# A change to a kernel

A Trainium2 kernel in raw Bass. Each change is traced through the code before it is run; then its result is given, and at the end why.

## The inputs

From the reference program:

~~~python
D_MODEL = 1024
BATCH = 1
SEQ = 512
DEPTH = 1
CHUNK = 64
D_CONV = 1024
CONV_WIDTH = 3
HEAD_DIM = 64
N_HEADS = 16
D_ATT = N_HEADS * HEAD_DIM
Q_BLOCK = 128
N_GROUPS = 4
EXPERTS_PER_GROUP = 8
N_EXPERTS = N_GROUPS * EXPERTS_PER_GROUP
TOP_K = 2
D_EXPERT = 512
MOE_BLOCK = 256
EPS = 1e-6
SPLITS = (D_CONV, D_CONV, D_CONV, D_ATT, D_ATT, D_ATT, N_HEADS, D_MODEL, D_MODEL)
D_IN_PROJ = sum(SPLITS)
DEPTH_2 = 2
RMS_EPS = 1e-6
M_HEADS = 4
M_HEAD_DIM = D_MODEL // 4
M_WIDTH = M_HEADS * M_HEAD_DIM
CONV_K = 4
P_GROUPS = 4
P_WINDOWS = (2, 4, 8, 16)
P_GROUP_DIM = D_MODEL // 4
P_WIDTH = P_GROUPS * P_GROUP_DIM
A_IN = 3 * M_WIDTH + 2 * M_HEADS + 2 * P_WIDTH
A_OUT_IN = M_WIDTH + P_WIDTH
C_HEADS = 8
QK_NOPE = 128
QK_ROPE = 64
QK_HEAD = QK_NOPE + QK_ROPE
V_HEAD = 128
Q_LORA = 384
KV_LORA = 256
C_WIDTH = C_HEADS * V_HEAD
C_IN = Q_LORA + KV_LORA + QK_ROPE + C_WIDTH
ROPE_THETA = 10000.0
N_A = (DEPTH_2 + 1) // 2
N_C = DEPTH_2 // 2
_drawn_inputs = setup_inputs
def setup_inputs(seed=0):
    out = dict(first_inputs(seed))
    for name, value in second_inputs(seed + 1).items():
        if name != "x":
            out[name + "_2"] = value
    return out
def setup_inputs(seed=0):
    import zlib
    import numpy as np
    out = dict(_drawn_inputs(seed))
    spreads = {}
    factors = {'conv_b': 3.604,
     'a_norm_g_2': 2.745,
     'a_conv_b_2': 4.515,
     'a_head_norm_g_2': 7.774,
     'a_skip_2': 8.0,
     'c_norm_g_2': 8.0,
     'c_q_norm_g_2': 8.0,
     'c_kv_norm_g_2': 8.0,
     'c_qn_g_2': 8.0,
     'c_kn_g_2': 8.0}
    for name, (base, spread) in spreads.items():
        noise = np.random.default_rng([zlib.crc32(name.encode()), seed]).standard_normal(out[name].shape)
        drawn = base * np.exp(spread * noise) if base else spread * noise
        out[name] = __import__('jax').numpy.asarray(drawn.astype(out[name].dtype))
    for name, factor in factors.items():
        out[name] = (out[name] * factor).astype(out[name].dtype)
    return out
~~~

## The kernel

This version passes the check below. Parts that the changes do not touch are left out, as marked.

~~~python
from contextlib import ExitStack
import numpy as np
import concourse.bass as bass
from concourse import mybir
F32 = mybir.dt.float32
F32R = mybir.dt.float32r
BF16 = mybir.dt.bfloat16
I32 = mybir.dt.int32
ALU = mybir.AluOpType
ACT = mybir.ActivationFunctionType
AX_X = mybir.AxisListType.X
P = 128
SEQ = 512
D = 1024
TT = SEQ // P
KC = D // P
EPS = 1e-6
# ... lines 18 to 20 left out
NE = NG * EPG
FE = 512
FC = FE // P
CAP = 64
DEPTH = 3
TOPK = 2
OVF = SEQ * TOPK // CAP - 1
NBLK = NE + OVF + 1
MH, MD = 4, 256
# ... lines 30 to 43 left out
BASE = 16512
# ... lines 45 to 51 stand in the diff
C_ID, C_UP, C_ONE, C_CAUSAL, C_CAUSALT, C_BLOCK, C_IOTA, C_INVF, C_RCNT, C_BACK, C_ROW, C_SPARE, C_END = (
    0, 128, 256, 384, 512, 640, 768, 832, 864, 928, 936, 944, 945)
VECS = ["norm_mix_g", "conv_w0", "conv_w1", "conv_w2", "conv_b", "norm_ffn_g", "a_norm_g", "a_conv_w0",
# ... lines 55 to 76 left out
    rows = np.arange(TOPK)[:, None] * SEQ + np.arange(TT)[None, :] * P
# ... lines 78 to 88 left out
    n, steps, before = H1 * TT, [], ("qk", 0)
    after = {("qk", j): ("qk", j + 1) if j == 6 else ("gatt", j // 2) if j % 2 else ("v1", (j + 1) // 2) for j in range(1, 7)}
# ... lines 91 to 127 left out
def outputs_in_order():
# ... lines 129 to 136 left out
    o += [("mix_out", 0, t) for t in range(TT)] + [("h2T", 0, t) for t in range(TT)]
# ... lines 138 to 145 stand in the diff
        if h < MH:
# ... lines 147 to 167 left out
def banks_of(order):
    beside = {key for _, _, done, _, _, _ in head_steps() for key in done}
    used, place, turn, dense = [0] * 8, {}, 0, 0
    for key in order:
# ... lines 172 to 179 left out
        elif key[0] in ("h2T", "x4T"):
# ... lines 181 to 185 left out
        elif key[0] == "z3":
            b = 4 + key[2]
        elif key[0] == "cT":
# ... lines 189 to 194 stand in the diff
        else:
# ... lines 196 to 200 left out
def build_kernel(nc, t):
    with ExitStack() as ctx:
        def at(name, shape, dt, offset):
            return nc.alloc_sbuf_tensor_at(name, shape, dt, offset=offset)
        def big(name, i, dt=F32, shape=(P, KC, SEQ), extra=0):
            return at(name, list(shape), dt, A0 + i * BIG + extra)
        sems = {}
        def sem(name):
            if name not in sems:
# ... lines 210 to 218 stand in the diff
        place = [MISC]
        def misc(name, shape, dt):
            size = int(np.prod(shape[1:])) * (2 if dt == BF16 else 4)
# ... lines 222 to 232 left out
        ssq = misc("ssq", [P, 16], F32)
        ssum = misc("ssum", [P, 8], F32)
        r_fin = misc("r_fin", [P, TT], F32)
        var = misc("var", [P, 16], F32)
        root = misc("root", [P, 16], F32)
        rstd = misc("rstd", [P, 16], F32)
        newton = misc("newton", [P, 16], F32)
# ... lines 240 to 242 left out
        tok_w = misc("tok_w", [P, 2, TT], F32)
# ... lines 244 to 250 left out
        mark = misc("mark", [P, 8], F32)
        T0 = place[0]
        assert T0 + 12 * 2048 <= 229344, T0 + 12 * 2048
        def temp(name, i, shape=(P, 512), dt=F32, extra=0):
            return at(name, list(shape), dt, T0 + i * 2048 + extra)
        ident = const[:, C_ID:C_UP]
        def vcol(name, j):
            i = VECS.index(name) * KC + j
            return vec[:, i:i + 1]
        x_tok = big("x_tok", 2, shape=(P, TT, D))
        hT_hi = [big("h1T_hi", 0, F32R), big("h2T_hi", 0, F32R), big("h3T_hi", 4, F32R)]
        hT_lo = [big("h1T_lo", 1, F32R), big("h2T_lo", 1, F32R), big("h3T_lo", 6, F32R)]
# ... lines 263 to 272 left out
        x1_tok = big("x1_tok", 6, shape=(P, TT, D))
# ... lines 274 to 287 left out
        junk2 = big("junk2", 5, shape=(P, D))
        g_ffn = temp("g_ffn", 2, (P, D))
        xg = at("xg", [2 * CAP, D], F32, BASE + 2 * BIG)
        ys = [at(f"ys{p}", [CAP, D], F32, BASE + 2 * BIG + 8192 + 4096 * p) for p in range(2)]
# ... lines 292 to 294 left out
        hT = [temp(f"hT{p}", 6, (P, FC, CAP), extra=1024 * p) for p in range(2)]
# ... lines 296 to 302 stand in the diff
        les2 = temp("les2", 2, (P, TT, EPG), extra=256)
        cand = temp("cand", 2, (P, TT, EPG), extra=512)
        one1 = temp("one1", 2, (P, TT, EPG), extra=768)
# ... lines 306 to 317 left out
        blocks = temp("blocks", 8, (P, 8 + NE), extra=1280)
        slot_p, slot_q = (temp(n, 11, (CAP, 2), extra=512 + 32 * i) for i, n in enumerate(("slot_p", "slot_q")))
        starts_e = temp("starts_e", 9, (P, TOPK * TT, NE))
# ... lines 321 to 327 stand in the diff
        xcT_hi, xcT_lo = big("xcT_hi", 4, F32R), big("xcT_lo", 5, F32R)
        v2 = big("v2", 7, shape=(P, TT, MH, MD + 2))
        hm_tok = big("hm_tok", 6, shape=(P, TT, MH, MD))
# ... lines 331 to 339 left out
        g_i, g_x, g_abs, g_e, g_l, g_one, g_m = (temp(f"g_{n}", 5 + i, (MH, 512)) for i, n in enumerate("ixaelom"))
# ... lines 341 to 382 left out
        pT3_t = [temp("pT3_t0", 5, (P, TT, P)), temp("pT3_t1", 8, (P, TT, P)), big("pT3_t2", 2, shape=(P, TT, P), extra=8192)]
        nb3 = temp("nb3", 7, (P, 8), extra=1024)
        x3_dram = nc.dram_tensor("x3_dram", (SEQ, D), F32).ap()
# ... lines 386 to 391 stand in the diff
        slices = []
        slice_no = {}
# ... lines 394 to 396 left out
        def cols_of(w, a, n):
            return w.rearrange("(c p) n -> p c n", p=P)[:, :, a:a + n]
        half_turn, half_count = {}, [0]
        def add_wide(name, n, src, parts, cols):
            for b in range(parts // 4):
                add_slice((name, n, b), src[:, 4 * b:4 * b + 4, :], 4, cols)
                if b < parts // 4 - 1:
                    half_count[0] += 1
                    half_turn[(name, n, b)] = half_count[0]
# ... lines 406 to 424 left out
        for s in range(4):
            add_slice(("att_out", s), cols_of(t["w_att_out"], 256 * s, 256), KC, 256)
        for n in range(2):
# ... lines 428 to 439 stand in the diff
        for n, name in ((0, "zm"), (1, "xp"), (2, "zp")):
            for s in range(4):
                add_slice((name, s), cols_of(a_in, 2 * D + 8 + n * D + 256 * s, 256), KC, 256)
# ... lines 443 to 456 left out
        n_slices = len(slices)
# ... lines 458 to 471 left out
        order = outputs_in_order()
        results = sem("results")
        drained = [sem(f"drained{b}") for b in range(8)]
        place_of = banks_of(order)
        def bank_of(key):
            return bank[place_of[key][0]]
        def open_bank(pe, key):
            b, n = place_of[key]
            if n >= 1:
                pe.wait_ge(drained[b], n)
            return bank[b]
        def until_made(eng, key):
            eng.wait_ge(results, order[key] + 1)
            return bank_of(key)
        def until_taken(eng, key):
            b, n = place_of[key]
            eng.wait_ge(drained[b], n + 1)
        def took(ins, key):
            return ins.then_inc(drained[place_of[key][0]], 1)
# ... lines 491 to 508 left out
        hi_made = sem("hi_made")
        ssq_made, var_made, root_made, normed = sem("ssq_made"), sem("var_made"), sem("root_made"), sem("normed")
# ... lines 511 to 513 left out
        h2_stored, x3_stored = sem("h2_stored"), sem("x3_stored")
# ... lines 515 to 521 left out
        silu_made, gated_made, h_turned, h_copied = (sem(n) for n in ("silu_made", "gated_made", "h_turned", "h_copied"))
        left_done, right_done, y_made = sem("left_done"), sem("right_done"), sem("y_made")
        turn = sem("turn")
        moe_done, gfin_loaded = sem("moe_done"), sem("gfin_loaded")
# ... lines 526 to 529 left out
        block = ctx.enter_context(nc.Block())
        def over_values(eng):
# ... lines 532 to 538 stand in the diff
        def _(sp):
            def load_slice(n):
                src, _, _ = slices[n]
                if n >= RINGS and n not in range(slices1, slices1 + RINGS):
                    key = last_of[n - RINGS]
                    if key[0] == "half":
                        sp.wait_ge(sem("half_used"), key[1])
                    else:
                        sp.wait_ge(results, order[key] + 1)
# ... lines 548 to 570 left out
            for n in range(slices1):
                if n == slice_no[("conv_out", 0)]:
# ... lines 573 to 578 stand in the diff
                    sp.wait_ge(sem("gain_row_made"), 16)
                    sp.dma_start(g_ffn[:, :], gain_dram.rearrange("d o -> o d").to_broadcast([P, D])).then_inc(sem("g_ffn_loaded"), 16)
# ... lines 581 to 586 left out
            sp.wait_ge(results, order[("mix_out", 1, TT - 1)] + 1)
            load_gate(1)
            load_up(1)
            sp.wait_ge(results, order[("logits", 0)] + 1)
# ... lines 591 to 593 left out
            sp.wait_ge(h2_stored, 16 * TT)
# ... lines 595 to 600 stand in the diff
                load_down(e)
# ... lines 602 to 606 left out
            with sp.If(count > 0):
                with sp.Fori(0, OVF) as i:
                    with sp.If(count > i):
# ... lines 610 to 612 left out
                        sp.dma_start(ring_up[0][:, :, :], up_src(e)).then_inc(sem("ovf_up"), 16)
# ... lines 614 to 625 stand in the diff
                if n == first3:
                    until_taken(sp, ("zp", KC - 1))
                    sp.wait_ge(x3_stored, 16 * TT)
                    sp.dma_start(x4_tok[:, :, :], tok_view(x3_dram)).then_inc(sem("x3_back"), 16)
                    for k, g in enumerate(("c_qn_rope_g", "c_kn_rope_g")):
                        sp.dma_start(gr[:, k, :], t[g].unsqueeze(0).to_broadcast([P, ROPE])).then_inc(sem("gr_loaded"), 16)
# ... lines 632 to 638 left out
        def _(pool):
            steps = [0]
            def step(ins):
                steps[0] += 1
                ins.then_inc(pool_step, 1)
                pool.wait_ge(pool_step, steps[0])
# ... lines 645 to 699 left out
            with pool.If(count > 0):
                with pool.Fori(0, OVF) as i:
                    with pool.If(count > i):
# ... lines 703 to 706 left out
                        pool.sem_inc(turn, 1)
# ... lines 708 to 720 stand in the diff
                        nc.gpsimd.tensor_copy(put_row[1][:, :], put_row[0][:, :]).then_inc(sem("ovf_free"), 1)
# ... lines 722 to 733 left out
            for h in range(CH):
                p, own, other = h % 2, half_rows(h % 2), half_rows(1 - h % 2)
                if h >= 2:
                    pool.wait_ge(results, order[("S3", TT * (h - 2) + TT - 1)] + 1)
# ... lines 738 to 748 left out
        def _(act):
            steps, his, ssqs, roots, vars_ = [0], [0], [0], [0], [0]
            def step(ins):
                steps[0] += 1
                ins.then_inc(act_step, 1)
                act.wait_ge(act_step, steps[0])
            def copy(out, in_, scale=1.0):
                return nc.scalar.activation(out, in_, ACT.Copy, scale=scale)
            def split(n, end):
                if n >= end:
                    return
                act.wait_ge(w_landed[n % RINGS], landings(n))
                if first_gained <= n < end_gained:
                    for c, gain in enumerate(gains_of(n)):
                        ins = copy(ring_view(w_hi, n)[:, c, :], ring_view(raw, n)[:, c, :], gain)
                    ins.then_inc(w_hi_made, 1)
                else:
                    copy(ring_view(w_hi, n), ring_view(raw, n)).then_inc(w_hi_made, 1)
            def split_wide(name, n, parts, end):
                for b in range(parts // 4):
                    split(slice_no[(name, n, b)] + 2, end)
                    if b < parts // 4 - 1:
                        act.wait_ge(sem("half_used"), half_turn[(name, n, b)])
            def evict_hi(key, hi, scale=1.0):
                src = until_made(act, key)
                copy(hi, src[:, :], scale).then_inc(hi_made, 1)
            def squares(src, out, col):
                if ssqs[0]:
# ... lines 777 to 786 stand in the diff
            act.wait_ge(sem("mark_set"), 1)
            step(nc.scalar.activation(mark[:, 3:4], mark[:, 5:6], ACT.Sqrt))
# ... lines 789 to 791 left out
            def right_scaled(r, dst, src, at_=0):
                act.wait_ge(sem(f"factors_made{r}"), 1)
                for tt in range(TT):
                    copy(dst[:, tt, D // 2:], src[:, tt, D // 2:], rstd[:, at_ + tt:at_ + tt + 1]).then_inc(sem(f"right_scaled{r}"), 1)
# ... lines 796 to 934 left out
            for tt in range(TT):
                act.wait_ge(sem("h2_rows"), tt + 1)
                nc.scalar.dma_start(h2_dram[tt * P:(tt + 1) * P, :], h2g[:, tt, :]).then_inc(h2_stored, 16)
            act.wait_ge(sem("router_e1"), 1)
            nc.scalar.activation(eg[:, :, :], cand_g[:, :, :], ACT.Exp).then_inc(sem("router_e2"), 1)
            act.wait_ge(sem("router_e3"), 1)
            nc.scalar.activation(sm[:, 6, 0:4], sm[:, 5, 0:4], ACT.Exp).then_inc(sem("router_e4"), 1)
# ... lines 942 to 946 left out
            def y_rows(e):
# ... lines 948 to 950 left out
                copy(ys[e % 2][:, 0:512], y_bank(e)[0:CAP, :])
# ... lines 952 to 959 stand in the diff
                    with act.If(count > i):
                        act.wait_ge(sem("ovf_gate_made"), i + 1)
# ... lines 962 to 990 stand in the diff
# ... lines 991 to 993 left out
            for j in range(KC):
# ... lines 995 to 997 left out
                if j % 2 == 0:
# ... lines 999 to 1029 stand in the diff
                    took(copy(dst[:, j, :], src[:, :], scale), (name, j))
# ... lines 1031 to 1114 left out
                act.wait_ge(sem("half_used"), half_turn[("w_out2", 1, b)])
# ... lines 1116 to 1216 left out
        def _(pe):
            def parts3(out, sh, sl, mh, ml, start, stop):
                pe.matmul(out, sh, mh, start=start, stop=False)
                pe.matmul(out, sh, ml, start=False, stop=False)
                return pe.matmul(out, sl, mh, start=False, stop=stop)
            def weights(n):
                pe.wait_ge(w_hi_made, splits_before(n + 1))
                pe.wait_ge(w_lo_made, splits_before(n + 1))
                return ring_view(w_hi, n), ring_view(w_lo, n)
            def feature_major(name, s, key, xh, xl, ready=None):
                wh, wl = weights(slice_no[(name, s)])
                for a in range(2):
                    k = key(2 * s + a)
                    out = open_bank(pe, k)
                    for c in range(KC):
                        if ready and s == 0 and a == 0:
                            ready(c)
                        ins = parts3(out[:, :], wh[:, c, a * P:(a + 1) * P], wl[:, c, a * P:(a + 1) * P],
                                     xh[:, c, :], xl[:, c, :], c == 0, c == KC - 1)
                    ins.then_inc(results, 1)
# ... lines 1237 to 1272 left out
                            ins.then_inc(sem("half_used"), 1)
            def chunk_taken(name, *rest):
                return lambda c: until_taken(pe, (name, *rest, c))
# ... lines 1276 to 1282 left out
            def transposes(key, pieces):
                out = open_bank(pe, key)
                at_ = 0
                for src, n in pieces:
                    ins = pe.transpose(out[0:src.shape[-1], at_:at_ + n], src, ident)
                    at_ += n
                ins.then_inc(results, 1)
            def idle_turns(out, n):
                for _ in range(n):
                    pe.transpose(out[:, 0:P], ident, ident)
            def scaled_turn(r, key, src):
                for j in range(KC):
                    if j == 0:
                        pe.wait_ge(sem(f"left_scaled{r}"), TT)
                    if j == KC // 2:
                        pe.wait_ge(sem(f"right_scaled{r}"), TT)
                    transposes((*key, j), [(src[:, tt, j * P:(j + 1) * P], P) for tt in range(TT)])
# ... lines 1300 to 1426 left out
            ins.then_inc(results, 1)
# ... lines 1428 to 1433 left out
            ins.then_inc(results, 1)
# ... lines 1435 to 1437 left out
            def turn_pair(c):
# ... lines 1439 to 1445 stand in the diff
            def up_product(out, w, x, done):
# ... lines 1447 to 1505 left out
            with pe.If(count > 0):
                with pe.Fori(0, OVF) as i:
                    with pe.If(count > i):
# ... lines 1509 to 1513 left out
                        up_product(bank[2], ring_gate[0], xT, sem("ovf_gate_made"))
                        pe.wait_ge(sem("ovf_up"), i * 16 + 16)
                        up_product(bank[4], ring_up[0], xT, sem("ovf_up_made"))
                        pe.wait_ge(sem("ovf_hx"), i + 1)
# ... lines 1518 to 1542 stand in the diff
                for tp in range(2):
                    out = open_bank(pe, ("v2", h, tp))
                    for a in range(2):
                        tk = slice((2 * tp + a) * P, (2 * tp + a + 1) * P)
# ... lines 1547 to 1549 left out
                    ins.then_inc(results, 1)
            pe.wait_ge(sem("xc_lo"), KC)
            pe.wait_ge(sem("xc_hi"), KC)
            for name in ("q2", "k2"):
                wh, wl = weights(slice_no[(name, 0)])
# ... lines 1555 to 1561 left out
            pe.wait_ge(sem("g_em_made"), 1)
# ... lines 1563 to 1694 left out
        def _(dve):
            steps, his, ssqs, norms = [0], [0], [0], [0]
            V = nc.vector
            def step(ins):
                steps[0] += 1
                ins.then_inc(dve_step, 1)
                dve.wait_ge(dve_step, steps[0])
# ... lines 1702 to 1721 left out
            def split_wide(name, n, parts, end):
                for b in range(parts // 4):
                    split(slice_no[(name, n, b)] + 2, end)
                    if b < parts // 4 - 1:
                        dve.wait_ge(sem("half_used"), half_turn[(name, n, b)])
            def evict_lo(key, hi, lo, scale=None):
                src = until_made(dve, key)
                his[0] += 1
                dve.wait_ge(hi_made, his[0])
                took(V.scalar_tensor_tensor(out=lo, in0=src[:, :], scalar=1.0 if scale is None else scale,
                                            in1=hi.bitcast(F32), op0=ALU.mult, op1=ALU.subtract), key)
            def rsqrt(n, width, waits, src=ssq, halved=False):
                ssqs[0] += waits
                if waits:
                    dve.wait_ge(ssq_made, ssqs[0])
# ... lines 1737 to 1740 left out
                if isinstance(width, tuple):
                    for a, b, w in width:
                        ins = V.tensor_scalar(var[:, a:b], src[:, a:b], 1.0 / w, EPS, ALU.mult, ALU.add)
                else:
# ... lines 1745 to 1755 stand in the diff
                step(V.tensor_tensor(r, r, w, ALU.mult))
            def left_scaled(r, dst, src, at_=0):
                V.memset(mark[:, 6:7], 0.0).then_inc(sem(f"factors_made{r}"), 1)
                for tt in range(TT):
                    V.tensor_scalar(dst[:, tt, 0:D // 2], src[:, tt, 0:D // 2], rstd[:, at_ + tt:at_ + tt + 1], None, ALU.mult)\
                        .then_inc(sem(f"left_scaled{r}"), 1)
# ... lines 1762 to 1764 left out
            V.memset(mark[:, 5:6], 1.0).then_inc(sem("mark_set"), 1)
# ... lines 1766 to 2052 left out
            for e in range(NE):
                gated(e)
# ... lines 2055 to 2060 stand in the diff
                    with dve.If(count > i):
                        dve.wait_ge(sem("ovf_turned"), i + 1)
                        V.tensor_copy(xT[:, :, :], bank[0][:, :].rearrange("p (c n) -> p c n", c=KC)).then_inc(sem("ovf_xt"), 1)
                        dve.wait_ge(sem("ovf_silu"), i + 1)
# ... lines 2065 to 2108 stand in the diff
                    his[0] += 1
                    dve.wait_ge(hi_made, his[0])
# ... lines 2111 to 2120 left out
                    took(ins, ("xm", j))
                    if j == 2 * s:
# ... lines 2123 to 2129 stand in the diff
            step(V.tensor_copy(g_i[:, :], src[P // 2:P // 2 + MH, :]))
            step(V.scalar_tensor_tensor(out=g_i[:, :], in0=src[0:MH, :], scalar=vec[0:MH, V_BI:V_BI + 1], in1=g_i[:, :],
                                        op0=ALU.add, op1=ALU.add))
            log_gate(src[LO:LO + MH, :], src[P // 2 + LO:P // 2 + LO + MH, :], g_x, g_abs, g_l, g_one, vec[0:MH, V_BG:V_BG + 1], sem("g_abs_made"), sem("g_log_made"))
            step(V.tensor_tensor(g_i[:, :], g_i[:, :], g_x[:, :], ALU.subtract))
            step(V.tensor_tensor_scan(g_m[:, :], g_i[:, :], g_i[:, :], 0.0, ALU.max, ALU.max))
            V.tensor_tensor(g_abs[:, :], g_x[:, :], g_m[:, :], ALU.add).then_inc(sem("g_m_made"), 1)
            step(V.tensor_scalar(g_m[:, :], g_m[:, :], -1.0, None, ALU.mult))
            step(V.tensor_copy(neg_m[0:MH, :], g_m[:, :]))
# ... lines 2139 to 2151 stand in the diff
                until_made(dve, (name, KC - 1))
# ... lines 2153 to 2286 left out
                dve.wait_ge(sem("half_used"), half_turn[("w_out2", 1, b)])
# ... lines 2288 to 2462 left out
~~~

## The check

Each version is built for the chip and then run in the instruction-level simulator with its race detector on. The run must end, and the outputs must be finite and agree with the reference within bounds. A version can fail by a data race, a semaphore race, a deadlock, NaN or inf, wrong values, a read of memory that it has not written, or a refusal by the build. The simulator fills memory that was never written with NaN and refuses most reads of bytes that still belong to an earlier tile.

## Change 1, to the kernel above

~~~diff
--- before.py
+++ after.py
@@ -45,7 +45,8 @@
 SLICE = 8192
 RINGS = 3
 BIG = 16384
-TILES2, TILE_ON_PE = (0, 2, 1, 3), 1
+TILES_ON_PE = (1, 2)
+OM_BANKS, TURN_BANKS = ((1, 5, 2, 4), (0, 3, 6, 7)), ((0, 3), (6, 7))
 A0 = BASE + 2 * RINGS * SLICE
 V2_PAD = 128
 MISC = A0 + 8 * BIG + V2_PAD
@@ -138,8 +139,10 @@
     for t in range(TT):
         o += [("mix_out", 1, t)] + [("h2T", 1, t - 1)] * (t >= 1)
     o += [("h2T", 1, TT - 1), ("logits", 0), ("ranks", 0), ("table", 0), ("table", 1)]
-    o += [("hT", 1, j) for j in range(KC)] + [("xm", j) for j in range(KC)]
-    o += [("gates", 0)] + [("om", n, t) for n in range(2) for t in range(TT)]
+    o += [("x2T", h, 0) for h in range(2)]
+    for t in range(TT):
+        o += [("x2T", h, t + 1) for h in range(2) if t + 1 < TT] + [("om", 0, t)]
+    o += [("om", 1, t) for t in range(TT)] + [("xm", j) for j in range(KC)] + [("gates", 0)]
     o += [("v2", h, tp) for h in range(MH) for tp in range(2)]
     o += [("q2", j) for j in range(KC)] + [("k2", j) for j in range(KC)] + [("cols", 0)]
     for h in range(MH + 1):
@@ -189,6 +192,10 @@
             b = key[1] % 4
         elif key[0] == "logits":
             b = 4
+        elif key[0] == "x2T":
+            b = TURN_BANKS[key[2] % 2][key[1]]
+        elif key[0] == "om":
+            b = OM_BANKS[key[1]][key[2]]
         elif key in beside:
             b = 6 + dense % 2
             dense += 1
@@ -210,9 +217,11 @@
                 sems[name] = ctx.enter_context(nc.semaphore(name))
             return sems[name]
         turned = ctx.enter_context(nc.psum_tensor("turned", [P, 1024], F32))
-        bank = [turned[:, 512 * (i // 3):512 * (i // 3) + 512] if i in (0, 3)
+        x2_psum = {tt: ctx.enter_context(nc.psum_tensor(f"x2_psum{tt}", [P, 1024], F32)) for tt in TILES_ON_PE}
+        pair_of = {0: (turned, 0), 3: (turned, 1), 6: (x2_psum[TILES_ON_PE[0]], 0), 7: (x2_psum[TILES_ON_PE[0]], 1),
+                   2: (x2_psum[TILES_ON_PE[1]], 0), 4: (x2_psum[TILES_ON_PE[1]], 1)}
+        bank = [pair_of[i][0][:, 512 * pair_of[i][1]:512 * pair_of[i][1] + 512] if i in pair_of
                 else ctx.enter_context(nc.psum_tensor(f"bank{i}", [P, 512], F32)) for i in range(8)]
-        x2_psum = turned
         raw = [at(f"w_raw{r}", [P, SLICE // 4], F32, BASE + r * SLICE) for r in range(RINGS)]
         w_lo = [at(f"w_lo{r}", [P, SLICE // 4], F32R, BASE + r * SLICE) for r in range(RINGS)]
         w_hi = [at(f"w_hi{r}", [P, SLICE // 4], F32R, BASE + (RINGS + r) * SLICE) for r in range(RINGS)]
@@ -296,7 +305,8 @@
         xT = temp("xT", 4, (P, KC, CAP))
         sg, hx = temp("sg", 5, (P, FC, CAP)), temp("hx", 5, (P, FC, CAP), extra=1024)
         gfin = temp("gfin", 10, (P, D))
-        w_diag = temp("w_diag", 1, (P, TOPK, P))
+        ga = temp("ga", 8, (P, D))
+        w_diag = temp("w_diag", 1, (P, len(TILES_ON_PE), TOPK, P))
         w_router = temp("w_router", 0, (P, KC, 36))
         lg = temp("lg", 1, (P, TT, 36))
         les = temp("les", 2, (P, TT, EPG))
@@ -321,7 +331,8 @@
         slot_r, slot_u, slot_g = (temp(n, 11, (CAP, NBLK), extra=1024 + 192 * i) for i, n in enumerate(("slot_r", "slot_u", "slot_g")))
         ovt = temp("ovt", 9, (P, 16, NE))
         ovs = temp("ovs", 11, (P, 32))
-        y1_tok, y2_tok = big("y1_tok", 0, shape=(P, TT, D)), big("y2_tok", 1, shape=(P, TT, D))
+        ovf_xg, ovf_ys = (big(n, 3, shape=(CAP, D), extra=4096 * i) for i, n in enumerate(("ovf_xg", "ovf_ys")))
+        y1_tok, y2_tok = big("y1_tok", 2, shape=(P, TT, D)), big("y2_tok", 3, shape=(P, TT, D))
         x2g_tok = big("x2g_tok", 7, shape=(P, TT, D))
         x2n_tok = big("x2n_tok", 4, shape=(P, TT, D))
         xmT_hi, xmT_lo = big("xmT_hi", 2, F32R), big("xmT_lo", 3, F32R)
@@ -386,6 +397,7 @@
         h2_dram = nc.dram_tensor("h2_dram", (SEQ, D), F32).ap()
         y_dram = nc.dram_tensor("y_dram", (TOPK * SEQ + CAP, D), F32).ap()
         gain_dram = nc.dram_tensor("gain_dram", (D, 1), F32).ap()
+        gain2_dram = nc.dram_tensor("gain2_dram", (D, 1), F32).ap()
         tok_view = lambda a: a.rearrange("(t p) d -> p t d", p=P)
         x_v = tok_view(t["x"])
         out_v = tok_view(t["out"])
@@ -428,12 +440,12 @@
             add_wide("mix_out", n, cols_of(t["w_out"], 512 * n, 512), KC, 512)
         slices1 = len(slices)
         a_in = t["a_w_in"]
+        for n in range(2):
+            add_wide("om", n, cols_of(a_in, D + 512 * n, 512), KC, 512)
         for s in range(4):
             add_slice(("xm", s), cols_of(a_in, 256 * s, 256), KC, 256)
         per_head = lambda w: w.rearrange("h (c p) n -> p (h c) n", p=P)
         add_slice(("gates", 0), t["w_gates"], KC, P)
-        for n in range(2):
-            add_wide("om", n, cols_of(a_in, D + 512 * n, 512), KC, 512)
         add_slice(("v2", 0), per_head(t["a_w_v"]), KC, 256)
         add_slice(("q2", 0), per_head(t["a_w_q"]), KC, 256)
         add_slice(("k2", 0), per_head(t["a_w_k"]), KC, 256)
@@ -532,7 +544,7 @@
             eng.wait_ge(sem("over_made"), 1)
             count = eng.value_load(over[0:1, 16:17], min_val=0, max_val=OVF)
             return count, lambda i: eng.value_load(over[0:1, bass.ds(i, 1)], min_val=0, max_val=NE - 1)
-        moe_first = order[("hT", 1, 0)]
+        moe_first = order[("x2T", 0, 0)]
         def moe_drained(b):
             return len([key for key, (at_, _) in place_of.items() if at_ == b and order[key] < moe_first])
         @block.sync
@@ -573,6 +585,9 @@
                     g0 = VECS.index("norm_ffn_g") * KC
                     sp.dma_start(gain_dram.rearrange("(c p) o -> p c o", p=P), t["vecs"][:, g0:g0 + KC].unsqueeze(2),
                                  allow_slow_non_contiguous=True).then_inc(sem("gain_row_made"), 16)
+                    g1 = VECS.index("a_norm_g") * KC
+                    sp.dma_start(gain2_dram.rearrange("(c p) o -> p c o", p=P), t["vecs"][:, g1:g1 + KC].unsqueeze(2),
+                                 allow_slow_non_contiguous=True).then_inc(sem("gain2_row_made"), 16)
                 if n == slice_no[("mix_out", 0, 0)]:
                     until_taken(sp, ("OT1", KC - 1))
                     sp.dma_start(x1_tok[:, :, :], x_v).then_inc(x_back, 16)
@@ -595,6 +610,8 @@
             load_down(2)
             sp.wait_ge(sem("over_made"), 1)
             sp.dma_start(gfin[:, :], t["norm_final_g"].unsqueeze(0).to_broadcast([P, D])).then_inc(gfin_loaded, 16)
+            sp.wait_ge(sem("gain2_row_made"), 16)
+            sp.dma_start(ga[:, :], gain2_dram.rearrange("d o -> o d").to_broadcast([P, D])).then_inc(sem("ga_loaded"), 16)
             for e in range(DEPTH, NE):
                 load_gate(e)
                 load_up(e)
@@ -614,12 +631,12 @@
                         sp.dma_start(ring_down[0][:, :, :], down_src(e)).then_inc(sem("ovf_down"), 16)
             sp.wait_ge(moe_done, 1)
             y_v = y_dram[0:TOPK * SEQ, :].rearrange("(k t p) d -> k p t d", k=TOPK, p=P)
-            for tt in TILES2:
+            for tt in range(TT):
                 sp.dma_start(y1_tok[:, tt, :], y_v[0, :, tt, :]).then_inc(sem(f"y1_loaded{tt}"), 16)
                 sp.dma_start(y2_tok[:, tt, :], y_v[1, :, tt, :]).then_inc(sem(f"y2_loaded{tt}"), 16)
             for tt in range(TT):
                 sp.wait_ge(sem("x3_made"), tt + 1)
-                sp.dma_start(x3_dram[tt * P:(tt + 1) * P, :], x1_tok[:, tt, :]).then_inc(x3_stored, 16)
+                sp.dma_start(x3_dram[tt * P:(tt + 1) * P, :], x2g_tok[:, tt, :]).then_inc(x3_stored, 16)
             first3 = slice_no[("w_out2", 0, 0)]
             for n in range(slices1 + RINGS, n_slices):
                 load_slice(n)
@@ -708,13 +725,13 @@
                         nc.gpsimd.tensor_copy(put_row[0][:, :], table[:, bass.ds(i + NE, 1), 1]).then_inc(sem("ovf_rows"), 1)
                         pool.wait_ge(sem("ovf_rows"), i * 2 + 2)
                         pool.sem_inc(turn, 1)
-                        pool.indirect_dma_start(out=xg[0:CAP, :], out_offset=None, in_=h2_dram,
+                        pool.indirect_dma_start(out=ovf_xg[:, :], out_offset=None, in_=h2_dram,
                                                 in_offset=bass.IndirectOffsetOnAxis(ap=get_row[0:CAP, :], axis=0),
                                                 bounds_check=SEQ - 1, oob_is_err=False).then_inc(sem("ovf_x"), 16)
                         pool.wait_ge(sem("ovf_ys"), i + 1)
                         pool.sem_inc(turn, 1)
                         pool.indirect_dma_start(out=y_dram, out_offset=bass.IndirectOffsetOnAxis(ap=put_row[0][:, :], axis=0),
-                                                in_=ys[0][:, :], in_offset=None,
+                                                in_=ovf_ys[:, :], in_offset=None,
                                                 bounds_check=TOPK * SEQ - 1, oob_is_err=False).then_inc(sem("ovf_out"), 16)
                         pool.wait_ge(sem("ovf_out"), i * 16 + 16)
                         pool.sem_inc(turn, 1)
@@ -777,10 +794,10 @@
                     act.wait_ge(ssq_made, ssqs[0])
                 ssqs[0] += 1
                 nc.scalar.activation(out, src, ACT.Square, accum_out=ssq[:, col:col + 1]).then_inc(ssq_made, 1)
-            def take_root(n):
+            def take_root(n, at_=0):
                 vars_[0] += 1
                 act.wait_ge(var_made, vars_[0])
-                nc.scalar.activation(root[:, 0:n], var[:, 0:n], ACT.Sqrt).then_inc(root_made, 1)
+                nc.scalar.activation(root[:, at_:at_ + n], var[:, at_:at_ + n], ACT.Sqrt).then_inc(root_made, 1)
             nc.scalar.dma_start(const[:, :], t["consts"]).then_inc(loaded, 16)
             nc.scalar.dma_start(vec[:, :], t["vecs"]).then_inc(loaded, 16)
             nc.scalar.dma_start(pos_i[:, :], t["positions"]).then_inc(loaded, 16)
@@ -952,8 +969,11 @@
                 copy(ys[e % 2][:, 512:1024], y_bank(e)[CAP:, :]).then_inc(y_made, 1)
             for e in range(NE):
                 silu(e)
+                if e == NE - 1:
+                    split(slices1, n_slices)
                 y_rows(e)
-            split(slices1, n_slices)
+            act.wait_ge(h_turned, NE)
+            split(slices1 + 1, n_slices)
             count, _ = over_values(act)
             with act.If(count > 0):
                 with act.Fori(0, OVF) as i:
@@ -962,29 +982,49 @@
                         nc.scalar.activation(sg[:, :, :], bank[2][:, 0:FC * CAP].rearrange("p (f c) -> p f c", f=FC),
                                              ACT.Silu).then_inc(sem("ovf_silu"), 1)
                         act.wait_ge(sem("ovf_y_made"), i + 1)
-                        copy(ys[0][:, 0:512], bank[6][0:CAP, :])
-                        copy(ys[0][:, 512:1024], bank[7][0:CAP, :]).then_inc(sem("ovf_ys"), 1)
+                        copy(ovf_ys[:, 0:512], bank[6][0:CAP, :])
+                        copy(ovf_ys[:, 512:1024], bank[7][0:CAP, :]).then_inc(sem("ovf_ys"), 1)
             step(nc.scalar.activation(mark[:, 3:4], const[:, C_ONE:C_ONE + 1], ACT.Sqrt))
             act.wait_ge(moe_done, 1)
-            made = 0
-            for tt in TILES2:
-                made += 1
-                act.wait_ge(sem("x2_made"), made)
-                if tt == TILE_ON_PE:
-                    squares(x2_psum[:, :], junk2[:, :], tt)
+            split(slices1 + 2, n_slices)
+            def x2_squares(tt):
+                if tt in TILES_ON_PE:
+                    act.wait_ge(sem(f"x2g_made{tt}"), 1)
+                    squares(x2_psum[tt][:, :], junk2[:, :], 2 * tt)
                 else:
-                    squares(x1_tok[:, tt, :], junk2[:, :], tt)
-                    made += 1
-                    act.wait_ge(sem("x2_made"), made)
-                squares(x2g_tok[:, tt, :], junk2[:, :], TT + tt)
-            take_root(2 * TT)
-            right_scaled(1, x2n_tok, x2g_tok, TT)
-            for j in range(KC):
-                evict_hi(("hT", 1, j), hT_hi[1][:, j, :], vcol("a_norm_g", j))
-            split(slices1 + 1, n_slices)
-            act.wait_ge(sem("r_fin_made"), 1)
+                    act.wait_ge(sem(f"x2_made{tt}"), 1)
+                    squares(x1_tok[:, tt, :], junk2[:, :], 2 * tt)
+            def x2g_squares(tt):
+                act.wait_ge(sem(f"x2g_made{tt}"), 1)
+                squares(x2g_tok[:, tt, :], junk2[:, :], 2 * tt + 1)
+            def x2T_high(tt):
+                for h in range(2):
+                    src = until_made(act, ("x2T", h, tt))
+                    copy(hT_hi[1][:, 4 * h:4 * h + 4, tt * P:(tt + 1) * P], src[:, :].rearrange("p (c n) -> p c n", c=4)).then_inc(hi_made, 1)
+            x2_squares(0)
+            x2g_squares(0)
+            take_root(2, 0)
+            for tt in range(1, TT):
+                x2T_high(tt - 1)
+                x2_squares(tt)
+                x2g_squares(tt)
+                take_root(2, 2 * tt)
+            x2T_high(TT - 1)
             for tt in range(TT):
-                copy(x1_tok[:, tt, :], x2g_tok[:, tt, :], r_fin[:, tt:tt + 1]).then_inc(sem("x3_made"), 1)
+                copy(x2g_tok[:, tt, :], x2g_tok[:, tt, :], rstd[:, 2 * tt:2 * tt + 1]).then_inc(sem("x3_made"), 1)
+            def om_out(n, tt):
+                src = until_made(act, ("om", n, tt))
+                took(nc.scalar.activation(hm_tok[:, tt, 2 * n:2 * n + 2, :], src[:, :].rearrange("p (h n) -> p h n", h=2),
+                                          ACT.Sigmoid), ("om", n, tt))
+            for tt in range(TT):
+                om_out(0, tt)
+            act.wait_ge(sem("half_used"), half_turn[("om", 0, 0)])
+            split(slice_no[("om", 1, 1)], n_slices)
+            split(slice_no[("xm", 0)], n_slices)
+            act.wait_ge(sem("half_used"), half_turn[("om", 1, 0)])
+            split(slice_no[("xm", 1)], n_slices)
+            for tt in range(TT):
+                om_out(1, tt)
             def conv_silu(j):
                 until_taken(act, ("xm", j))
                 if j >= 2:
@@ -999,31 +1039,18 @@
                     split(slice_no[("xm", j // 2)] + 2, n_slices)
             conv_silu(KC - 1)
             split(slice_no[("gates", 0)] + 2, n_slices)
-            split(slice_no[("om", 0, 0)] + 2, n_slices)
             act.wait_ge(sem("g_abs_made"), 1)
             step(nc.scalar.activation(g_e[:, :], g_abs[:, :], ACT.Exp, scale=-1.0))
             nc.scalar.activation(g_l[:, :], g_e[:, :], ACT.Ln, bias=1.0).then_inc(sem("g_log_made"), 1)
-            for s in range(2):
-                if s == 0:
-                    act.wait_ge(sem("half_used"), half_turn[("om", 0, 0)])
-                    split(slice_no[("om", 0, 1)] + 2, n_slices)
-                else:
-                    split_wide("om", s, KC, n_slices)
-                for tt in range(TT):
-                    src = until_made(act, ("om", s, tt))
-                    if s == 0 and tt == 0:
-                        act.wait_ge(x3_stored, 16 * TT)
-                    took(nc.scalar.activation(hm_tok[:, tt, 2 * s:2 * s + 2, :], src[:, :].rearrange("p (h n) -> p h n", h=2),
-                                              ACT.Sigmoid), ("om", s, tt))
-                if s == 0:
-                    act.wait_ge(sem("g_m_made"), 1)
-                    nc.scalar.activation(g_e[:, :], g_abs[:, :], ACT.Exp, scale=-1.0).then_inc(sem("g_em_made"), 1)
+            act.wait_ge(x3_stored, 16 * TT)
             copy(v2[:, :, :, MD:], const[:, C_ONE:C_ONE + 2 * TT * MH].rearrange("p (t h n) -> p t h n", t=TT, h=MH))
             for h in range(MH):
                 for tp in range(2):
                     src = until_made(act, ("v2", h, tp))
                     took(copy(v2[:, 2 * tp:2 * tp + 2, h, 0:MD], src[:, :].rearrange("p (t n) -> p t n", t=2)), ("v2", h, tp))
             split(slice_no[("v2", 0)] + 2, n_slices)
+            act.wait_ge(sem("g_m_made"), 1)
+            nc.scalar.activation(g_e[:, :], g_abs[:, :], ACT.Exp, scale=-1.0).then_inc(sem("g_em_made"), 1)
             for name, dst, scale in (("q2", q2T, 1.0), ("k2", k2T, MD ** -0.5)):
                 for j in range(KC):
                     src = until_made(act, (name, j))
@@ -1439,7 +1466,7 @@
                 rows = xg[:, :].rearrange("t (p c) -> t c p", c=KC)
                 return pe.transpose(turned[:, c * P:(c + 1) * P], rows[:, c, :], ident)
             def turn_rows(done):
-                rows = xg[0:CAP, :].rearrange("t (p c) -> t c p", c=KC)
+                rows = ovf_xg[:, :].rearrange("t (p c) -> t c p", c=KC)
                 for c in range(KC):
                     ins = pe.transpose(bank[0][:, c * CAP:(c + 1) * CAP], rows[:, c, :], ident[0:CAP, 0:CAP])
                 ins.then_inc(done, 1)
@@ -1518,25 +1545,44 @@
                         pe.wait_ge(sem("ovf_down"), i * 16 + 16)
                         down_product(ring_down[0], hx, sem("ovf_y_made"))
             pe.wait_ge(moe_done, 1)
-            idle_turns(bank[6], 22)
-            for a in range(2):
-                pe.matmul(bank[3 * a][:, :], ident, x1_tok[:, TILE_ON_PE, a * 512:(a + 1) * 512], start=True, stop=False)
-            pe.wait_ge(sem("w_diag_made"), TOPK)
-            pe.wait_ge(sem(f"y1_loaded{TILE_ON_PE}"), 16)
-            for a in range(2):
-                pe.matmul(bank[3 * a][:, :], w_diag[:, 0, :], y1_tok[:, TILE_ON_PE, a * 512:(a + 1) * 512], start=False, stop=False)
-            pe.wait_ge(sem(f"y2_loaded{TILE_ON_PE}"), 16)
-            for a in range(2):
-                ins = pe.matmul(bank[3 * a][:, :], w_diag[:, 1, :], y2_tok[:, TILE_ON_PE, a * 512:(a + 1) * 512], start=False, stop=True)
-            ins.then_inc(sem("x2_summed"), 1)
-            pe.wait_ge(sem("x2_made"), 2 * TT - 2)
-            idle_turns(bank[6], 24)
-            scaled_turn(1, ("hT", 1), x2n_tok)
+            halves_of = lambda a: slice(a * 512, (a + 1) * 512)
+            for tt in TILES_ON_PE:
+                for a in range(2):
+                    pe.matmul(x2_psum[tt][:, halves_of(a)], ident, x1_tok[:, tt, halves_of(a)], start=True, stop=False)
+            pe.wait_ge(sem("w_diag_made"), TOPK * len(TILES_ON_PE))
+            for k, tt in enumerate(TILES_ON_PE):
+                pe.wait_ge(sem(f"y1_loaded{tt}"), 16)
+                for a in range(2):
+                    pe.matmul(x2_psum[tt][:, halves_of(a)], w_diag[:, k, 0, :], y1_tok[:, tt, halves_of(a)], start=False, stop=False)
+                pe.wait_ge(sem(f"y2_loaded{tt}"), 16)
+                for a in range(2):
+                    ins = pe.matmul(x2_psum[tt][:, halves_of(a)], w_diag[:, k, 1, :], y2_tok[:, tt, halves_of(a)], start=False, stop=True)
+                ins.then_inc(sem("x2_summed"), 1)
+            def turn_x2(tt):
+                pe.wait_ge(sem("x2n_made"), tt + 1)
+                for h in range(2):
+                    transposes(("x2T", h, tt), [(x2n_tok[:, tt, (4 * h + c) * P:(4 * h + c + 1) * P], P) for c in range(4)])
+            def om_part(tt, b):
+                wh, wl = weights(slice_no[("om", 0, b)])
+                tk = slice(tt * P, (tt + 1) * P)
+                until_taken(pe, ("x2T", b, tt))
+                out = open_bank(pe, ("om", 0, tt)) if b == 0 else bank_of(("om", 0, tt))
+                for c in range(4):
+                    ins = parts3(out[:, :], hT_hi[1][:, 4 * b + c, tk], hT_lo[1][:, 4 * b + c, tk], wh[:, c, :], wl[:, c, :],
+                                 b == 0 and c == 0, b == 1 and c == 3)
+                return ins
+            turn_x2(0)
+            for tt in range(TT):
+                ins = om_part(tt, 0)
+                if tt + 1 < TT:
+                    turn_x2(tt + 1)
+                else:
+                    ins.then_inc(sem("half_used"), 1)
+                om_part(tt, 1).then_inc(results, 1)
+            token_wide("om", 1, 512, [(hT_hi[1], hT_lo[1], 0), (hT_hi[1], hT_lo[1], 4)])
             for s in range(4):
-                feature_major("xm", s, lambda j: ("xm", j), hT_hi[1], hT_lo[1], chunk_taken("hT", 1))
+                feature_major("xm", s, lambda j: ("xm", j), hT_hi[1], hT_lo[1])
             narrow(("gates", 0), hT_hi[1], hT_lo[1])
-            for n in range(2):
-                token_wide("om", n, 512, [(hT_hi[1], hT_lo[1], 0), (hT_hi[1], hT_lo[1], 4)])
             all_taken("xm", KC)
             wh, wl = weights(slice_no[("v2", 0)])
             for h in range(MH):
@@ -1745,11 +1791,11 @@
                     ins = V.tensor_scalar(var[:, 0:n], src[:, 0:n], 1.0 / width, EPS, ALU.mult, ALU.add)
                 ins.then_inc(var_made, 1)
                 newton_steps(n)
-            def newton_steps(n):
+            def newton_steps(n, at_=0):
                 dve.wait_ge(var_made, norms[0])
                 dve.wait_ge(root_made, norms[0])
-                r, w, v = rstd[:, 0:n], newton[:, 0:n], var[:, 0:n]
-                step(V.reciprocal(r, root[:, 0:n]))
+                r, w, v = (x[:, at_:at_ + n] for x in (rstd, newton, var))
+                step(V.reciprocal(r, root[:, at_:at_ + n]))
                 step(V.tensor_tensor(w, r, r, ALU.mult))
                 step(V.tensor_tensor(w, w, v, ALU.mult))
                 step(V.tensor_scalar(w, w, -0.5, 1.5, ALU.mult, ALU.add))
@@ -2055,6 +2101,8 @@
                 if e % 2 == 1 and e + 1 < NE:
                     x_copy(e // 2 + 1)
                 h_copy(e)
+            split(slices1, n_slices)
+            split(slices1 + 1, n_slices)
             count, _ = over_values(dve)
             with dve.If(count > 0):
                 with dve.Fori(0, OVF) as i:
@@ -2065,44 +2113,68 @@
                         dve.wait_ge(sem("ovf_up_made"), i + 1)
                         V.tensor_tensor(hx[:, :, :], sg[:, :, :], bank[4][:, 0:FC * CAP].rearrange("p (f c) -> p f c", f=FC), ALU.mult)\
                             .then_inc(sem("ovf_hx"), 1)
-            for q in range(TOPK):
-                V.tensor_scalar(w_diag[:, q, :], ident, tok_w[:, q, TILE_ON_PE:TILE_ON_PE + 1], None, ALU.mult)\
-                    .then_inc(sem("w_diag_made"), 1)
+            for k, tt in enumerate(TILES_ON_PE):
+                for q in range(TOPK):
+                    V.tensor_scalar(w_diag[:, k, q, :], ident, tok_w[:, q, tt:tt + 1], None, ALU.mult).then_inc(sem("w_diag_made"), 1)
             dve.wait_ge(moe_done, 1)
-            split(slices1, n_slices)
-            made = 0
-            for tt in TILES2:
-                if tt == TILE_ON_PE:
-                    dve.wait_ge(sem("x2_summed"), 1)
-                    made += 1
-                    V.tensor_tensor(x2g_tok[:, tt, :], x2_psum[:, :], gfin[:, :], ALU.mult).then_inc(sem("x2_made"), 1)
-                    continue
+            dve.wait_ge(gfin_loaded, 16)
+            dve.wait_ge(sem("ga_loaded"), 16)
+            before2 = ssqs[0]
+            ssqs[0] += 2 * TT
+            def x2_add(tt):
                 dve.wait_ge(sem(f"y1_loaded{tt}"), 16)
                 step(V.scalar_tensor_tensor(out=x1_tok[:, tt, :], in0=y1_tok[:, tt, :], scalar=tok_w[:, 0, tt:tt + 1],
                                             in1=x1_tok[:, tt, :], op0=ALU.mult, op1=ALU.add))
                 dve.wait_ge(sem(f"y2_loaded{tt}"), 16)
-                made += 1
                 V.scalar_tensor_tensor(out=x1_tok[:, tt, :], in0=y2_tok[:, tt, :], scalar=tok_w[:, 1, tt:tt + 1],
-                                       in1=x1_tok[:, tt, :], op0=ALU.mult, op1=ALU.add).then_inc(sem("x2_made"), 1)
-                if made == 1:
-                    dve.wait_ge(gfin_loaded, 16)
-                dve.wait_ge(sem("x2_made"), made)
-                made += 1
-                V.tensor_tensor(x2g_tok[:, tt, :], x1_tok[:, tt, :], gfin[:, :], ALU.mult).then_inc(sem("x2_made"), 1)
-            ssqs[0] += 2 * TT
-            dve.wait_ge(ssq_made, ssqs[0])
-            step(V.tensor_scalar(var[:, 0:TT], ssq[:, 0:TT], 1.0 / D, EPS, ALU.mult, ALU.add))
-            step(V.tensor_scalar(ssum[:, 0:TT], ssq[:, TT:2 * TT], 1.0 / D, None, ALU.mult))
-            norms[0] += 1
-            V.scalar_tensor_tensor(out=var[:, TT:2 * TT], in0=var[:, 0:TT], scalar=EPS, in1=ssum[:, 0:TT],
-                                   op0=ALU.mult, op1=ALU.add).then_inc(var_made, 1)
-            newton_steps(2 * TT)
-            left_scaled(1, x2n_tok, x2g_tok, TT)
-            V.tensor_copy(r_fin[:, :], rstd[:, 0:TT]).then_inc(sem("r_fin_made"), 1)
-            V.memset(mark[:, 2:3], 0.0).then_inc(sem("r_fin_made"), 1)
-            for j in range(KC):
-                evict_lo(("hT", 1, j), hT_hi[1][:, j, :], hT_lo[1][:, j, :], vcol("a_norm_g", j))
-            split(slices1 + 1, n_slices)
+                                       in1=x1_tok[:, tt, :], op0=ALU.mult, op1=ALU.add).then_inc(sem(f"x2_made{tt}"), 1)
+            def x2_gained(tt):
+                if tt in TILES_ON_PE:
+                    dve.wait_ge(sem("x2_summed"), TILES_ON_PE.index(tt) + 1)
+                    src = x2_psum[tt][:, :]
+                else:
+                    dve.wait_ge(sem(f"x2_made{tt}"), 1)
+                    src = x1_tok[:, tt, :]
+                V.tensor_tensor(x2g_tok[:, tt, :], src, gfin[:, :], ALU.mult).then_inc(sem(f"x2g_made{tt}"), 1)
+            def x2_factors(tt):
+                a, b = 2 * tt, 2 * tt + 1
+                dve.wait_ge(ssq_made, before2 + b + 1)
+                step(V.tensor_scalar(var[:, a:a + 1], ssq[:, a:a + 1], 1.0 / D, EPS, ALU.mult, ALU.add))
+                step(V.tensor_scalar(ssum[:, a:a + 1], ssq[:, b:b + 1], 1.0 / D, None, ALU.mult))
+                norms[0] += 1
+                V.scalar_tensor_tensor(out=var[:, b:b + 1], in0=var[:, a:a + 1], scalar=EPS, in1=ssum[:, a:a + 1],
+                                       op0=ALU.mult, op1=ALU.add).then_inc(var_made, 1)
+                newton_steps(2, a)
+                V.scalar_tensor_tensor(out=x2n_tok[:, tt, :], in0=x2g_tok[:, tt, :], scalar=rstd[:, b:b + 1], in1=ga[:, :],
+                                       op0=ALU.mult, op1=ALU.mult).then_inc(sem("x2n_made"), 1)
+            def x2T_low(tt):
+                at_ = slice(tt * P, (tt + 1) * P)
+                for h in range(2):
+                    src = until_made(dve, ("x2T", h, tt))
+                    his[0] += 1
+                    dve.wait_ge(hi_made, his[0])
+                    took(V.tensor_tensor(hT_lo[1][:, 4 * h:4 * h + 4, at_], src[:, :].rearrange("p (c n) -> p c n", c=4),
+                                         hT_hi[1][:, 4 * h:4 * h + 4, at_].bitcast(F32), ALU.subtract), ("x2T", h, tt))
+            x2_add(0)
+            x2_gained(0)
+            x2_factors(0)
+            x2_gained(1)
+            x2T_low(0)
+            x2_factors(1)
+            x2_gained(2)
+            x2_add(3)
+            x2T_low(1)
+            x2_factors(2)
+            x2_gained(3)
+            x2T_low(2)
+            x2_factors(3)
+            x2T_low(3)
+            split(slices1 + 2, n_slices)
+            dve.wait_ge(sem("half_used"), half_turn[("om", 0, 0)])
+            split(slice_no[("om", 1, 1)], n_slices)
+            split(slice_no[("xm", 0)], n_slices)
+            dve.wait_ge(sem("half_used"), half_turn[("om", 1, 0)])
+            split(slice_no[("xm", 1)], n_slices)
             for s in range(4):
                 for j in (2 * s, 2 * s + 1):
                     src = until_made(dve, ("xm", j))
@@ -2123,7 +2195,6 @@
                         split(slice_no[("xm", s)] + 2, n_slices)
             src = until_made(dve, ("gates", 0))
             split(slice_no[("gates", 0)] + 2, n_slices)
-            split(slice_no[("om", 0, 0)] + 2, n_slices)
             dve.wait_ge(sem("xc_hi"), KC)
             step(V.memset(neg_m[:, :].bitcast(F32), 0.0))
             step(V.memset(g_one[:, :], 1.0))
@@ -2139,13 +2210,6 @@
             took(V.tensor_tensor(neg_m[LO:LO + MH, :], g_m[:, :], neg_m[0:MH, :].bitcast(F32), ALU.subtract), ("gates", 0))
             until_taken(dve, ("gates", 0))
             V.memset(mark[:, 1:2], 0.0).then_inc(sem("nm_made"), 1)
-            for n in range(2):
-                if n == 0:
-                    dve.wait_ge(sem("half_used"), half_turn[("om", 0, 0)])
-                    split(slice_no[("om", 0, 1)] + 2, n_slices)
-                else:
-                    split_wide("om", n, KC, n_slices)
-                until_made(dve, ("om", n, TT - 1))
             until_made(dve, ("v2", MH - 1, 1))
             split(slice_no[("v2", 0)] + 2, n_slices)
             for name in ("q2", "k2"):
~~~

### Trace

1. The hunks, in order.
- Constants: `TILES_ON_PE = (1, 2)`, `OM_BANKS`, `TURN_BANKS`.
- Output order: x2T/om(0), om(1), xm, gates. `banks_of` fixes the banks of x2T and om.
- PSUM: `turned` = banks 0,3; x2_psum1 = 6,7; x2_psum2 = 2,4.
- SBUF: `ga` in temp 8-9, `w_diag` 2048 bytes in temp 1, ovf_xg/ovf_ys in big 3, y1/y2 in big 2/3.
- DRAM: `gain2_dram`. Slices: om ahead of xm. `moe_first` now looks up `("x2T", 0, 0)`.
- SP: gain2 and ga loads, y loads in order 0..3, x3 stored from x2g_tok.
- Pool: overflow gather and scatter use the new buffers.
- ACT: `take_root` offset, earlier splits, per-tile squares/roots, x2T_high, x3 copies, om_out before xm, g_em_made moved after v2.
- PE: two tiles summed, om_part interleaved with turn_x2.
- DVE: earlier splits, per-tile factors, x2T_low, old split sites removed.

2. PSUM space and operands. Three [P,1024] tensors take six banks; banks 1 and 5 make eight. Each matmul writes 512 fp32, one bank. Every DVE gain multiply has one PSUM input, `x2_psum[tt]`, and gfin in SBUF. `w_diag` is 2*2*128*4 = 2048 bytes, exactly slot 1. It is written after the last h_copy, and its consumers wait for 4 increments. Legal.

3. Does the results count agree? The order gives x2T(0,0), x2T(1,0), x2T(0,1), x2T(1,1), om(0,0), ..., x2T(0,3), x2T(1,3), om(0,2), om(0,3). PE: turn_x2(0) gives 2; om_part(0,0) gives none; turn_x2(1) gives 2; om_part(0,1) gives 1. At tt=3 there is no turn, only om. Then token_wide om 1, xm, gates. It agrees at the first, middle and last trip.

4. Do the banks clash?
- x2T(h,1) uses 6,7, which held x2_psum1, and no `drained` increment covers that tensor. But turn_x2(1) waits x2n_made >= 2, and x2_factors(1) waits `ssq_made` for both squares of tile 1, ACT's PSUM read among them. DVE's own read preceded x2g_made1. Closed.
- om(0,2) in bank 2: om_part(2,0) waits x2T(0,2) taken, which follows x2n_made 3 and so both reads of x2_psum2. om(0,3) in bank 4 is later still.
- x2T(h,2) returns to 0,3 after `open_bank` sees x2T_low(0); x2T(h,3) likewise after low(1).
- The transposes between om_part(tt,0) and om_part(tt,1) lie in 0,3,6,7 while the open om groups lie in 1,5,2,4. The Trainium skill's PSUM page says `first_mm` clears a whole bank; none of those banks is shared, so the partial sum stands.
- The first x2_psum writes follow `pe.wait_ge(moe_done, 1)`, after the last y rows were copied and scattered.

5. Does the ACT/DVE interleaving deadlock? DVE: add(0), gained(0), factors(0) waits before2+2. ACT: squares 0 and 1 of tile 0, then take_root(2,0) waits var_made; DVE's newton waits the root. x2n_made=1, PE turns tile 0, ACT x2T_high(0). DVE gained(1), low(0); ACT squares tile 1 after x2g_made1; DVE factors(1) waits before2+4. Tile 2 has gained(2) before low(1), factors(2). For tile 3, add(3) precedes gained(3), ACT waits x2_made3, and factors(3) waits before2+8. PE's om_part(0,0) needs w_hi/w_lo of slices1, and om_part(0,1) needs slices1+1; DVE and ACT split both before the overflow loop. No cycle there.

6. Same-engine hazards on DVE: var[a] and ssum[a] end in `step`; var[b] is fenced by var_made in newton_steps; rstd by its last `step`. x2_add's first op is stepped, and x2_gained waits x2_made for tiles 0,3. take_root reads both columns after var_made. Ordered. The arithmetic holds: rstd[b] comes from ssum + EPS*var, and x2n is multiplied by `ga`, replacing the gain formerly applied at eviction.

7. Slices relative to slices1: om00 0, om01 1, om10 2, om11 3, xm 4-7, gates 8, v2 9, q2 10, k2 11. Splits: 0,1,2, then 3,4,5, then xm+2 = 6..9, gates+2 = 10, v2+2 = 11. None is missing, so the removed split of om00+2 is accounted for. Slice 3 reuses ring slot of 0: half_used for om(0,0) increments once, at tt=3, after the last use of that half. Slice 4 lands only after results of om(0,3), slice 5 after half_used of om(1,0). SP reaches slice 3 after x3_made 4, made by ACT before om_out, so SP does not hold PE up.

8. Early w_hi splits against MoE buffers. xg is at BASE+32768, the address of w_hi1; ys is at BASE+40960, w_hi2. If slices1 is a multiple of 3, slices1+1 goes to w_hi1 after h_turned = NE, and slices1+2 to w_hi2 after moe_done. Overflow no longer touches xg or ys, which agrees. w_hi0 (BASE+24576) is written by ACT after silu(31) but before y_rows(31); whether that range holds the down weights of expert 31 is in left-out lines. The load positions are also unseen.

9. Overflow: ovf_xg is [64,1024] at big 3, ovf_ys 4096 bytes above; disjoint. The gather, turn_rows, the ACT copies and the scatter all use the new names. y2_tok in big 3 loads after moe_done. Which ring lies in big 3 is left out.

10. Lifetimes.
- x3 copy rewrites x2g_tok[tt] in place; DVE's reads precede x2n_made 4, which precedes x2T_high(3). rstd[2tt] is not rewritten before that copy in the printed tail.
- v2 (big 7) is first written after `act.wait_ge(x3_stored, 16 * TT)`.
- hm_tok (big 6) replaces x1_tok: om_out(0,0) follows x2T_high(3), past every reader of x1_tok, and stores no longer read it.
- xmT in big 2,3 replaces y1/y2: xm follows all x2 sums. hT_hi/lo in 0,1 no longer meet y1/y2, which explains the move.
- g_e lies in slot 8 under `ga`; it is written after gates, past every x2n.

11. `ga` lands in temp 8-9 during MoE, over blocks, starts_e and ovt. The load follows `over_made`, hence the overflow computation in ovt. Later readers of blocks or other MoE temps in slots 8-9 are in left-out lines; nothing printed shows one.

12. g_em_made moved: ACT waits g_m_made after v2. DVE makes it after g_log_made, which ACT gives before v2. PE waits g_em_made after q2/k2, whose drains follow that ACT op. No cycle.

13. Weighing: no printed line gives a fault. The riskiest new access is the write of x2T tile 1 into banks 6,7, closed by `pe.wait_ge(sem("x2n_made"), tt + 1)`. What remains are possible races in unseen placements: w_hi0 before y_rows(31), and ga over slots 8-9. The version is expected to pass, with a data race as the next candidate.

Verdict before the run: it passes the check (chance of passing: 72 in 100).

### Result

The version passed the check.

## Why change 1 passed

A near version failed with a data race:

~~~text
PsumBankConflict: PSUM bank conflict (core 0): DVE READ(x2_psum1) and the earlier Activation READ(x2_psum1) both use PSUM bank 2, partitions 0-31, and nothing orders them: the earlier instruction is Activation instruction #438 and engine DVE is only synchronized with Activation instructions through #437.
Prior Instruction I-2441 : ACT Activation wait:S[ssq_made]>=14 out=[dt.float32@junk2_150_set:[[1024, 128], [1, 1024]], dt.float32@ssq_66_set+2:[[16, 128], [1, 1]]] in=[dt.float32@x2_psum1_set:[[1024, 128], [1, 1024]], 0, 1, 0] func=ActivationFunctionType.Square  update:S[ssq_made]++1
[cut]
~~~

From that version to this one:

~~~diff
--- before.py
+++ after.py
@@ -990,5 +990,5 @@
             def x2_squares(tt):
                 if tt in TILES_ON_PE:
-                    act.wait_ge(sem("x2_summed"), TILES_ON_PE.index(tt) + 1)
+                    act.wait_ge(sem(f"x2g_made{tt}"), 1)
                     squares(x2_psum[tt][:, :], junk2[:, :], 2 * tt)
                 else:
@@ -1006,6 +1006,6 @@
             take_root(2, 0)
             for tt in range(1, TT):
+                x2T_high(tt - 1)
                 x2_squares(tt)
-                x2T_high(tt - 1)
                 x2g_squares(tt)
                 take_root(2, 2 * tt)
~~~

The easiest place to break is the summed tile in PSUM, which two engines read. DVE's `V.tensor_tensor(x2g_tok[:, tt, :], src, gfin[:, :], ALU.mult)` reads `x2_psum[tt]` for tiles 1 and 2, and Activation's `squares(x2_psum[tt][:, :], junk2[:, :], 2 * tt)` reads the same two banks. The PSUM page decides the case: two engines on one bank and quadrant at once collide, reads against reads included.

In this version Activation first runs `act.wait_ge(sem(f"x2g_made{tt}"), 1)`, an increment attached to DVE's multiply, so DVE's read is complete.

The near version waited for `x2_summed`, the same event that releases DVE. Both reads could then start together. The message names that pair: DVE READ(x2_psum1) against the Activation Square I-2441, with DVE synchronized only through Activation instruction #437 and the Square being #438. Its "bank 2" is the checker's number; the code calls these banks 6 and 7.

The near diff also moves `x2T_high(tt - 1)` ahead of the squares. That likely only uses the time spent waiting: DVE issues `x2_gained(1)` before `x2T_low(0)`, so either order avoids a cycle (the other order with the new wait is not run).

PE's reuse of banks 6 and 7 is closed by `pe.wait_ge(sem("x2n_made"), tt + 1)`. The pass is in the simulator; the chip was not run.

The trace in hindsight. The forecast was right. Steps 4 and 5 hold the deciding order: "DVE's own read preceded x2g_made1" and "ACT squares tile 1 after x2g_made1". Neither asks whether the two PSUM reads may overlap, and step 13 ranks PE's later write as the riskiest access instead, so the real risk is closed only in passing.

Step 2 is false in "Every DVE gain multiply has one PSUM input": tiles 1 and 2 have one, while tiles 0 and 3 read `x1_tok` and `gfin`, both in SBUF.

Steps 8, 9 and 11 rested on left-out lines, and step 8 also on `slices1` being a multiple of 3. The result settles, for the simulator, the doubts over w_hi0 before y_rows(31) and over `ga` in slots 8 and 9. It settles the ring placement beside the overflow buffers only if the inputs of the check enter the branch under `count > 0`, which nothing printed shows.

To carry over. When a change lets both Activation and DVE read a matmul result straight from PSUM, check that one engine's read waits on the other's completion, because a shared wait on the producer orders neither read against the other.
